# A change to a kernel

A Trainium2 kernel in raw Bass. Each change is traced through the code before it is run; then its result is given, and at the end why.

## The inputs

From the reference program:

~~~python
D_MODEL = 1024
BATCH = 1
SEQ = 256
DEPTH = 2
CHUNK = 64
D_HEAD = 64
QBLOCK = 128
ROPE_THETA = 10000.0
EPS = 1e-6
A_HEADS = 4
A_DV = 2 * D_HEAD
B_HEADS = 8
B_LOOKBACK = 8
B_BAND = (B_LOOKBACK + 1) * CHUNK
B_MAX_REL = 256
B_REL_SIZE = CHUNK + B_MAX_REL
C_HEADS = 4
C_DV = 2 * D_HEAD
N_BRANCH = 3
D_FF = 2816
A_QK = A_HEADS * 2 * D_HEAD
A_V = A_HEADS * A_DV
B_QKV = B_HEADS * D_HEAD
C_QK = C_HEADS * D_HEAD
C_V = C_HEADS * C_DV
SPLITS = (A_QK, A_QK, A_V, B_QKV, B_QKV, B_QKV, C_QK, C_QK, C_V, C_V, N_BRANCH * D_MODEL)
IN_COLS = sum(SPLITS)
DEPTH_2 = 1
GRID_W = 64
CTX_LEN = 256
D_MIX = D_MODEL
F_WIDTH = D_MIX // 4
N_FGROUPS = 4
FGROUP_DIM = F_WIDTH // N_FGROUPS
SSD_WIDTH = D_MIX - F_WIDTH
SSD_HEAD_DIM = 64
SSD_HEADS = SSD_WIDTH // SSD_HEAD_DIM
SSD_GROUPS = 4
HEADS_PER_GROUP = SSD_HEADS // SSD_GROUPS
D_STATE = 128
BC_WIDTH = SSD_GROUPS * D_STATE
CONV_DIM = SSD_WIDTH + 2 * BC_WIDTH
D_CONV = 7
CHUNK_2 = 128
XBC_OFF = F_WIDTH + SSD_WIDTH
def setup_inputs(seed=0):
    out = dict(first_inputs(seed))
    for name, value in second_inputs(seed + 1).items():
        if name != "x":
            out[name + "_2"] = value
    return out
def setup_inputs(seed=0):
    import zlib
    import numpy as np
    out = dict(_drawn_inputs(seed))
    spreads = {}
    factors = {'ffn1_norm': 3.332,
     'a_q_norm': 4.504,
     'a_k_norm': 4.52,
     'a_lambda_q1': 4.159,
     'a_subln': 4.328,
     'b_q_norm': 8.0,
     'b_k_norm': 8.0,
     'c_out_norm': 16.975,
     'ffn2_norm': 4.953,
     'b_ada_2': 13.679,
     'g_post_mix_2': 23.712,
     'g_post_ffn_2': 23.832,
     'conv_b_2': 46.529,
     'd_skip_2': 46.222,
     'g_ssd_2': 23.336,
     'a_lambda_q2': 3.685,
     'b_rel_bias': 3.731,
     'ctx_2': 8.0,
     'c_ctx_2': 7.156,
     'g_pre_mix_2': 7.481,
     'g_pre_ffn_2': 6.224,
     'a_log_2': 3.793}
    for name, (base, spread) in spreads.items():
        noise = np.random.default_rng([zlib.crc32(name.encode()), seed]).standard_normal(out[name].shape)
        drawn = base * np.exp(spread * noise) if base else spread * noise
        out[name] = __import__('jax').numpy.asarray(drawn.astype(out[name].dtype))
    for name, factor in factors.items():
        out[name] = (out[name] * factor).astype(out[name].dtype)
    return out
~~~

## The kernel

This version passes the check below. Parts that the changes do not touch are left out, as marked.

~~~python
import math
from contextlib import ExitStack
import numpy as np
import concourse.bass as bass
from concourse import mybir
F32 = mybir.dt.float32
F32R = mybir.dt.float32r
ALU = mybir.AluOpType
ACT = mybir.ActivationFunctionType
AX = mybir.AxisListType
P = 128
D = 1024
KT = D // P
S = 256
# ... lines 15 to 35 left out
WOUT20 = WIN20 + WIN2_SLABS
FFN30 = WOUT20 + 4
# ... lines 38 to 70 left out
    after = {}
# ... lines 72 to 87 left out
def at_least(eng, sem, n):
    if n > 0:
        eng.wait_ge(sem, n)
# ... lines 91 to 94 left out
        self.eng, self.sem, self.n = eng, sem, 0
    def done(self, ins):
        self.n += 1
        ins.then_inc(self.sem, 1)
        self.eng.wait_ge(self.sem, self.n)
# ... lines 100 to 115 left out
ROW = 64
NH = 12
NG = 4
XC = 6
# ... lines 120 to 125 left out
def build_program(nc, t):
# ... lines 127 to 147 left out
    ident = sb("ident", [P, P])
# ... lines 149 to 185 left out
    hid_hi, hid_lo = ([at(f"hid_{part}{b}", [P, 2, S], F32R, at_b + 2048 * j) for b, at_b in enumerate((c0, base[0]))]
                      for j, part in enumerate(("hi", "lo")))
# ... lines 188 to 219 left out
    def over(name, shape, dtype=F32):
        size = 4 * int(np.prod(shape[1:]))
        spare[0] += size
        return at(name, shape, dtype, spare[0] - size)
    xw0 = spare[0]
# ... lines 225 to 232 stand in the diff
    dft_tok = over("dft_tok", [P, ST, 2, S])
    dft_chan = over("dft_chan", [P, 2, P])
    seg0 = spare[0] = dft0 + 6144
    xw_c1 = over("xw_c1", [P, 2, 768])
    z_t = over("z_t", [P, XC, S])
# ... lines 238 to 246 left out
    cb_t = at("cb_t", [P, NG, S], F32, a0 + 12288)
    b_t = at("b_t", [P, NG, S], F32, a0 + 12288)
# ... lines 249 to 258 left out
    dA_rows = [[at(f"dA_rows{tt}{d}", [P, NH, P], F32, first) for d, first in enumerate(homes)]
               for tt, homes in enumerate(((v0, v0 + 6144), (xw0, dft0)))]
    c_t = at("c_t", [P, NG, S], F32, v0 + 12288)
# ... lines 262 to 274 left out
    seg = [at(f"seg{j}", [P, NH, P], F32, first) for j, first in enumerate((seg0, f0, seg1, seg1 + 6144))]
    u_t = at("u_t", [P, 2, S], F32, f0 + 6144)
# ... lines 277 to 284 left out
    dv, dabs, du, dln, dt_, dA = (tuple(part2(48) for _ in range(2)) for _ in range(6))
# ... lines 286 to 289 left out
    ps = ctx.enter_context(nc.psum_tensor("ps", [P, 8, 512], F32))
    ps_flat = ps[:, :, :].rearrange("p b n -> p (b n)")
    def sem(name):
        return ctx.enter_context(nc.semaphore(name))
# ... lines 294 to 314 left out
        sem(n) for n in ("gate_scaled", "gate_evac", "sig_ready", "hid_ready", "hid_hi_ready", "hid_lo_ready"))
# ... lines 316 to 335 left out
        sem(n) for n in ("csq_ready", "csum_done", "cvar_ready", "crsq_ready", "crs_ready", "cnorm_ready", "cmod_ready"))
# ... lines 337 to 339 left out
    cdt_done, csums_done, h0_ready = (
        sem(n) for n in ("cdt_done", "csums_done", "h0_ready"))
    dt_low, dt_act, a_exp, dA_ready = (sem(n) for n in ("dt_low", "dt_act", "a_exp", "dA_ready"))
    sq2_ready, sum2_done, var2_ready, rsq2_ready = (sem(n) for n in ("sq2_ready", "sum2_done", "var2_ready", "rsq2_ready"))
    hx_hi_ready, hx_lo_ready = sem("hx_hi_ready"), sem("hx_lo_ready")
    proj2_done = sem("proj2_done")
# ... lines 346 to 352 stand in the diff
    wx_ready, xw_ready, hdec_ready, xdt_ready = (sem(n) for n in ("wx_ready", "xw_ready", "hdec_ready", "xdt_ready"))
    states_done, h1_ready = sem("states_done"), sem("h1_ready")
    cb_done, seg_ready, yoff_done, yoff_ready, y_done = (
        sem(n) for n in ("cb_done", "seg_ready", "yoff_done", "yoff_ready", "y_done"))
# ... lines 357 to 367 left out
    def ada_used(eng, count):
        for slot in range(NS):
            at_least(eng, used[slot], max([ADA_PLACE[a] // NS + 1 for a in range(count) if ADA_PLACE[a] % NS == slot] + [0]))
# ... lines 371 to 383 left out
    def _(sp):
# ... lines 385 to 400 left out
        for l in range(DEPTH):
            first = l * LAYER_SLABS
            for pos in range(LAYER_SLABS):
                if l == 0 and pos in (5, FFN20 + 2):
                    at_least(sp, m_ready, 0 if pos == 5 else 2)
                    sp.dma_start(c_rows[:, :, :], t["c_rows"]).then_inc(c_landed, 16)
                if l == 0 and pos == PROJ0 - 5:
                    for dst, src in ((ident, "ident"), (rope_cos, "rope_cos"), (rope_sin, "rope_sin"), (decay, "decay")):
                        sp.dma_start(dst.ap(), t[src]).then_inc(const_landed, 16)
                if pos == (PROJ0 - 3 if l == 0 else 4):
                    at_least(sp, y_ready, 3 * l)
                    sp.dma_start(pv[:, :], t["pv"][l]).then_inc(pv_landed, 16)
                if pos == PROJ0 + 2:
                    at_least(sp, br_evac, 6 * l)
                    sp.dma_start(relbias[:, :, :], t["relbias"][l]).then_inc(bias_landed, 16)
                if l == 0 and pos == FFN20 + 8:
                    for dst, src in ((ctxT, "ctx"), (pc, "pc")):
                        sp.dma_start(dst.ap(), t[src]).then_inc(block2_landed, 16)
                if l == DEPTH - 1 and pos == FFN20 + 8:
                    sp.wait_ge(m_ready, 2 * DEPTH)
                    for dst, src in ((dft_tok, "dft_tok"), (dft_chan, "dft_chan"), (tri, "tri")):
                        sp.dma_start(dst.ap(), t[src]).then_inc(block2_landed, 16)
# ... lines 423 to 425 left out
        for j, (tt, cols) in enumerate(OUT_PIECES):
# ... lines 427 to 430 left out
    def _(pool):
        step = Steps(pool, pool_step)
        def cut_lo(g):
            slot = PLACE[g] % NS
            pool.wait_ge(hi_done[slot], SPLITS[g])
            for c in (slice(0, SLAB // 2), slice(SLAB // 2, SLAB))[1 if g in DT_SLABS else 0:]:
                ins = pool.tensor_tensor(wlo[:, slot, c], raw[:, slot, c], whi[:, slot, c].bitcast(F32), ALU.subtract)
            ins.then_inc(lo_done[slot], 1)
        def per_head(out, x, w):
            form = "p (h d) -> p h d"
            return pool.tensor_tensor(out.rearrange(form, d=64), x.rearrange(form, d=64),
                                      w.unsqueeze(2).to_broadcast([P, NH, 64]), ALU.mult)
# ... lines 443 to 467 left out
        for j in range(N_CTX):
# ... lines 469 to 471 left out
            for h in range(2):
                c = 2 * j + h
                if 1 <= c <= 10:
                    cols = slice(h * S, (h + 1) * S)
                    dst = cxs_t[:, c - 1, :] if c <= XC else cb_t[:, c - 1 - XC, :]
                    ins = pool.tensor_tensor(dst, cpost[:, j % 2, cols], ccex[:, j % 2, cols], ALU.mult)
# ... lines 478 to 480 left out
        for i in range(2):
            for d in range(2):
                ins = per_head(xw_c[i][:, d, :], cxs_tok[:, i, :], wc[:, 24 * i + 12 * d:24 * i + 12 * d + 12])
        ins.then_inc(xw_ready, 1)
        b2 = BLOCK2_0
        cut_lo(b2 + 2)
        pool.wait_ge(hx_lo_ready, 4)
        cut_lo(b2 + 3)
        cut_lo(b2 + 4)
        def silu(j):
            pool.wait_ge(conv_sig, j + 1)
            dst = xs_t[:, j, :] if j < XC else b_t[:, j - XC, :] if j < 10 else c_t[:, j - 10, :]
            pool.tensor_tensor(dst, pre[:, j % 3, :], cex[:, j % 3, :], ALU.mult).then_inc(conv_silu, 1)
        for p in range(5, 10):
            silu(2 * p - 10)
            silu(2 * p - 9)
            if p == 5:
                pool.wait_ge(dA_ready, 2)
            cut_lo(b2 + p)
        silu(10)
        cut_lo(b2 + 10)
# ... lines 502 to 505 left out
        for d in range(2):
            ins = per_head(xw_x[:, d, :], xs_tok[:, d, :], wx[:, 12 * d:12 * d + 12])
        ins.then_inc(xw_ready, 1)
        silu(12)
        pool.wait_ge(h0_ready, 1)
        for d in range(2):
            ins = per_head(hstate[:, d, 1, :], hstate[:, d, 0, :], tail_x[:, 24 + 12 * d:36 + 12 * d])
        ins.then_inc(hdec_ready, 1)
        silu(13)
        for tt in range(ST):
            for d in range(2):
                ins = per_head(xdt[:, tt, d, :], xs_tok[:, tt, :], dt_[1][:, 24 * tt + 12 * d:24 * tt + 12 * d + 12])
        ins.then_inc(xdt_ready, 1)
        for j in range(3):
            if j == 2:
                cut_lo(b2 + WOUT20 + 2)
# ... lines 522 to 524 left out
        cut_lo(b2 + WOUT20 + 3)
        cut_lo(b2 + FFN30)
    @block.scalar
    def _(act):
        step = Steps(act, act_step)
        def cut_hi(g):
# ... lines 531 to 535 left out
            act.activation(whi[:, slot, c], raw[:, slot, c], ACT.Copy).then_inc(hi_done[slot], 1)
        def first_hi(j):
            act.wait_ge(x_landed[j], 32 if j < 3 else 16)
            for k in (2 * j, 2 * j + 1):
                ins = act.activation(h1hi[:, k, :], xT[:, k, :], ACT.Identity, scale=gains_all[:, k:k + 1])
            ins.then_inc(h_hi_ready, 1)
        def first_pieces(j):
            for s in range(2):
                act.wait_ge(piece_landed[s][j], 32 if s == 0 and j in (1, 2) else 16)
                act.activation(piece(whi[:, s, :], j), piece(raw[:, s, :], j), ACT.Copy)\
                   .then_inc(piece_hi if j < 3 else hi_done[s], 1)
        def slab_halves():
            act.wait_ge(half_landed, 16)
            act.activation(whi[:, 2, 0:PART], raw[:, 2, 0:PART], ACT.Copy).then_inc(piece_hi, 1)
            act.wait_ge(landed[2], 16)
            act.activation(whi[:, 2, PART:SLAB], raw[:, 2, PART:SLAB], ACT.Copy).then_inc(hi_done[2], 1)
# ... lines 552 to 562 left out
        def token_rsqrt(n, width):
            act.wait_ge(var_ready, n + 1)
            step.done(act.activation(rsq0[:, 0:width], var[:, 0:width], ACT.Ln))
            act.activation(rsq0[:, 0:width], rsq0[:, 0:width], ACT.Exp, scale=-0.5).then_inc(rsq_ready, 1)
        def softplus_exp(v):
            act.wait_ge(dt_low, 2 * v + 1)
            act.activation(du[v], dabs[v], ACT.Exp, scale=-1.0).then_inc(dt_act, 1)
# ... lines 570 to 572 left out
        def ffn(g0, f):
# ... lines 574 to 576 left out
            def hidden_hi(i):
# ... lines 578 to 580 left out
                act.activation(hid_hi[i % 2][:, :, :], t_hid[:, :], ACT.Copy).then_inc(hid_hi_ready, 1)
            def ctx_half(j):
                return slice(S if j == 0 else 0, S if j == N_CTX - 1 else 2 * S)
            def ctx_conv(i):
# ... lines 585 to 588 left out
                if j is not None:
# ... lines 590 to 594 left out
                    act.activation(cpre[:, j % 2, cols], ps[:, bank, cols], ACT.Copy).then_inc(cpre_evac, 1)
                if i == 1:
                    act.activation(aexp, vec2("a_log"), ACT.Exp).then_inc(a_exp, 1)
# ... lines 598 to 605 left out
            def ctx_tokens(i):
# ... lines 607 to 611 left out
                for h in range(2):
                    c = 2 * j + h
                    if 1 <= c <= 10:
                        q = c - 1 if c <= XC else c - 1 - XC
                        dst = (cxs_tok if c <= XC else cb_tok)[:, :, q * P:(q + 1) * P]
# ... lines 617 to 622 left out
            for i in range(1, FI):
                if f == 3 and i == 8:
                    act.wait_ge(csums_done, 1)
                    act.activation(tail_c, ps[:, 6, 0:48], ACT.Exp).then_inc(tail_ready, 1)
                gate_sigmoid(i)
                if f == 2 and i == 1:
                    act.wait_ge(cvar_ready, 1)
                    step.done(act.activation(crsq[:, :], cvar[:, :], ACT.Ln))
                    act.activation(crsq[:, :], crsq[:, :], ACT.Exp, scale=-0.5).then_inc(crsq_ready, 1)
# ... lines 632 to 649 left out
        for l in range(DEPTH):
# ... lines 651 to 674 left out
            def group(g):
                slab_used(act, m + 2 * g + 1)
                for tt in range(ST):
                    ins = act.activation(group_out[g](tt), ps[:, 2 * (g % 2) + tt, :], ACT.Identity,
                                         scale=rscale[:, S + tt:S + tt + 1])
                ins.then_inc(proj_evac, 1)
            def head_squares(qk, dst, g):
                act.wait_ge(proj_evac, NGRP * l + g)
                act.activation(dst, qk[:, :, :, :].rearrange("p t c n -> p (t c n)"), ACT.Square).then_inc(head_sq, 1)
            def small_rsqrt(k, width):
                act.wait_ge(stats_ready, 4 * l + k + 1)
                step.done(act.activation(small[:, 32:32 + width], small[:, 0:width], ACT.Ln))
                act.activation(small[:, 32:32 + width], small[:, 32:32 + width], ACT.Exp,
                               scale=-0.5).then_inc(stats_rsq, 1)
            def evacuate(stage, dst, banks, first=2048):
                act.wait_ge(att_full, l * NATT + stage + 1)
                act.activation(dst, ps_flat[:, first:first + banks], ACT.Copy).then_inc(att_free, 1)
            def transposed_hi(stage, branch):
                first = Y_AT[branch]
                act.wait_ge(att_full, l * NATT + stage + 1)
                act.activation(yT_hi[:, first:first + 4, :], ps_flat[:, 2048:3072], ACT.Copy).then_inc(yT_hi_ready, 1)
            def exps(k, score):
                act.wait_ge(max_ready, 4 * l + k + 1)
                for h in range(8):
                    ins = act.activation(score[:, h, :], score[:, h, :], ACT.Exp,
# ... lines 700 to 708 left out
            act.activation(small[:, 226:228], small[:, 224:226], ACT.Exp).then_inc(lam_exp, 1)
# ... lines 710 to 785 left out
            for half in range(2):
                act.wait_ge(m_ready, 2 * l + half + 1)
                act.activation(m_hi[:, 4 * half:4 * half + 4, :], merged[:, 4 * half:4 * half + 4, :],
                               ACT.Copy).then_inc(m_hi_ready, 1)
# ... lines 790 to 799 left out
            if l == DEPTH - 1:
                act.wait_ge(cmod_ready, 1)
                slab_used(act, m - 1)
                for j in range(4):
                    c = slice(2 * j, 2 * j + 2)
                    act.activation(hhi[:, c, :], ctxT[:, c, :], ACT.Copy).then_inc(hc_hi_ready, 1)
            token_rsqrt(n + 2, S)
            ffn(m, 2 * l + 1)
        b2 = BLOCK2_0
        def rsqrt2(k):
# ... lines 810 to 813 left out
            else:
# ... lines 815 to 818 left out
                act.activation(rsqa[:, 0:width], ps[:, bank, 0:width], ACT.Ln, scale=1.0 / channels, bias=eps_v[:, :])                   .then_inc(sum_read, 1)
                act.wait_ge(sum_read, k + 1 if k < 3 else k)
            act.activation(rsqa[:, 0:width], rsqa[:, 0:width], ACT.Exp, scale=-0.5).then_inc(rsq2_ready, 1)
        cut_hi(b2 + 2)
# ... lines 823 to 825 left out
        cut_hi(b2 + 3)
        rsqrt2(0)
        cut_hi(b2 + 4)
        for j in range(4):
            for c in range(2):
                k = 2 * j + c
                act.wait_ge(gx_ready, k + 1)
                act.activation(hhi[:, k, :], gx[:, j % 2, c * S:(c + 1) * S], ACT.Identity,
                               bias=mods[:, k, 0:1]).then_inc(hx_hi_ready, 1)
        act.wait_ge(states_done, 1)
        for d in range(2):
# ... lines 837 to 842 stand in the diff
            c = CHUNK_OF["conv", j]
            wait_chunk(act, c)
            at_least(act, conv_silu, j - 2)
            act.activation(pre[:, j % 3, :], ps[:, c % 4, 0:S], ACT.Identity, scale=conv_w[:, j, TAPS // 2:TAPS // 2 + 1],
# ... lines 847 to 853 left out
        def tokens(q):
            act.wait_ge(tok_done, q + 1)
            dst = xs_tok[:, :, 2 * q * P:(2 * q + 2) * P] if q < 3 else b_tok[:, :, 2 * (q - 3) * P:(2 * q - 4) * P]
            act.activation(dst.rearrange("p t (c n) -> p c t n", n=P), ps[:, 6, :].rearrange("p (c t n) -> p c t n", t=ST, n=P),
                           ACT.Copy).then_inc(tok_ready, 1)
# ... lines 859 to 868 stand in the diff
                act.activation(tail_x, ps[:, 7, 128:224], ACT.Exp).then_inc(tail_ready, 1)
            if kind == "dt":
                wait_chunk(act, c)
                act.activation(dtT[:, :], ps[:, c % 4, 0:S], ACT.Copy).then_inc(dtT_ready, 1)
            elif kind == "conv":
                conv_base(j)
                if c == 5:
                    act.wait_ge(dft_done, 1)
                    act.activation(w1[:, :, :], ps_flat[:, 2048:3072], ACT.Copy).then_inc(dft_evac, 1)
                if c in (8, 10, 12, 15, 17):
                    tokens((8, 10, 12, 15, 17).index(c))
                if c in (9, 10, 11, 13, 14, 15):
                    seg_exps((9, 10, 11, 13, 14, 15).index(c))
                if j >= 1:
                    conv_sigmoid(j - 1)
                if j == 1:
                    softplus_exp(1)
                if j == 2:
                    softplus_ln(1)
            else:
                wait_chunk(act, c)
                dst = u_t[:, j, :] if j < 2 else z_t[:, j - 2, :]
                act.activation(dst, ps[:, c % 4, 0:S], ACT.Copy).then_inc(uz_evac, 1)
                if c == 12:
                    tokens(2)
            if c == 7:
                act.wait_ge(dft_done, 2)
                act.activation(u_t[:, :, :], ps[:, 6, :], ACT.Copy).then_inc(dft_evac, 1)
            if c % 2 == 1 and 1 <= c // 2:
                cut_hi(b2 + c // 2 + 4)
# ... lines 899 to 901 left out
        cut_hi(b2 + WOUT20 + 3)
        z_sigmoid(1)
        z_sigmoid(2)
        slab_used(act, b2 + WOUT20 - 1)
        act.activation(hhi[:, 0:2, :], u_t[:, :, :], ACT.Copy).then_inc(ycat_hi_ready, 1)
        for j in range(XC // 2):
            act.wait_ge(y_gated, j + 1)
            act.activation(sq[:, 2 * j:2 * j + 2, :], z_t[:, 2 * j:2 * j + 2, :], ACT.Square).then_inc(sq2_ready, 1)
            for m in (2 * j, 2 * j + 1):
                act.activation(zg[:, m, :], z_t[:, m, :], ACT.Identity, scale=vec2("g_ssd")[:, m:m + 1])
        rsqrt2(1)
        for j, (m, n) in enumerate(NORMED):
            act.wait_ge(y_normed, j + 1)
            act.activation(hhi[:, 2 + m:2 + m + n, :], zg[:, m:m + n, :], ACT.Copy).then_inc(ycat_hi_ready, 1)
        cut_hi(b2 + FFN30)
        def out_gate(k, src):
            act.activation(mix_g[:, k, :], src, ACT.Identity, scale=gmix[:, k:k + 1]).then_inc(out_gated, 1)
        def out_gate_square(k, src):
            act.activation(mix_gsq[:, k, :], src, ACT.Square, scale=gmix[:, k:k + 1]).then_inc(out_gsq, 1)
        for j in range(3):
            slab_used(act, b2 + WOUT20 + j)
# ... lines 923 to 927 left out
            if j == 1:
                cut_hi(b2 + FFN30 + 1)
# ... lines 930 to 933 left out
        slab_used(act, b2 + WOUT20 + 3)
# ... lines 935 to 938 left out
        cut_hi(b2 + FFN30 + 2)
        rsqrt2(3)
        for k in range(KT):
            act.wait_ge(gx_ready, KT + k + 1)
            act.activation(hhi[:, k, :], gx[:, k // 2 % 2, k % 2 * S:(k % 2 + 1) * S], ACT.Identity,
                           bias=mods[:, 3 * KT + k, 0:1]).then_inc(hx_hi_ready, 1)
        cut_hi(b2 + FFN30 + 3)
        ffn(b2 + FFN30, 2 * DEPTH)
        def ffn_gate(k):
            act.activation(gated[:, k, :], ps[:, k // 2, k % 2 * S:(k % 2 + 1) * S], ACT.Identity,
                           scale=gffn[:, k:k + 1]).then_inc(out_gated, 1)
        for j in range(4):
            if j < 3:
                act.wait_ge(acc_done, 3 * 2 * DEPTH + j + 1)
            else:
                slab_used(act, b2 + FFN30 + FFN_SLABS - 1)
# ... lines 955 to 959 left out
        for j in range(2):
            cols = slice(j * D // 2, (j + 1) * D // 2)
            act.wait_ge(out_turned, 3 + j)
            act.activation(x_rows[:, 1, cols], ps_flat[:, cols], ACT.Copy).then_inc(x_turned, 1)
    @block.tensor
    def _(pe):
# ... lines 966 to 975 left out
        LE, GE, GT, LT = (tri[:, j, :] for j in range(4))
        dAc, dAx = ([dA[v][:, 24 * i:24 * i + 24] for i in range(2)] for v in range(2))
# ... lines 978 to 982 left out
        def strips(bank, slot, parts):
            for part in parts:
                for k in range(KT):
                    q = k % 4
                    ins = pe.matmul(ps[32 * q:32 * q + 32, bank, 0:S], raw[:, slot, k * P:k * P + 32], part[:, k, :],
                                    start=(k < 4 and part is parts[0]), stop=(k >= 4 and part is parts[-1]),
# ... lines 989 to 1001 left out
        def ffn(g0, f, n, h_hi, h_lo):
# ... lines 1003 to 1027 left out
            def ctx_first(i):
# ... lines 1029 to 1042 left out
                if i == 8:
                    pe.wait_ge(dA_ready, 1)
# ... lines 1045 to 1052 left out
            def ctx_second(i):
# ... lines 1054 to 1061 left out
                if 0 <= j < N_CTX:
                    pe.wait_ge(cpre_evac, min(i - 1, N_CTX))
                    if i == 8:
                        pe.wait_ge(tail_ready, 1)
                    pe.wait_ge(cconv_silu, j + 1)
                    for h in range(2):
                        c = 2 * j + h
                        if 1 <= c <= 10:
                            src = cxs_t[:, c - 1, :] if c <= XC else cb_t[:, c - 1 - XC, :]
                            for tt in range(ST):
                                ins = pe.transpose(ps[:, bank, h * S + tt * P:h * S + (tt + 1) * P],
                                                   src[:, tt * P:(tt + 1) * P], ident[:, :])
# ... lines 1074 to 1139 left out
        for l in range(DEPTH):
# ... lines 1141 to 1201 left out
            def q_and_k(qk, heads_per_tile_cols):
                return [qk[:, tt, part, c * P:(c + 1) * P] for part in range(2)
# ... lines 1204 to 1346 left out
        b2 = BLOCK2_0
# ... lines 1348 to 1357 left out
        for d in range(2):
            for g in range(NG):
                ins = state(d, g, 4, [(cb_tok[:, i, :], xw_c[i][:, d, :]) for i in range(2)])
        ins.then_inc(states_done, 1)
        def projected(c, ins):
            if c % 2 == 0 and c < 22:
                ins.then_inc(proj2_done, 1)
            else:
                ins.then_inc(used[PLACE[b2 + c // 2] % NS], 1)
        for j in range(4):
# ... lines 1368 to 1371 left out
            if j == 3:
                projected(0, strips(0, PLACE[b2] % NS, (hhi[:, :, :].bitcast(F32), hlo[:, :, :].bitcast(F32))))
            for c in range(1, 4):
                slot = weights(b2 + c // 2) if j == 0 else PLACE[b2 + c // 2] % NS
# ... lines 1376 to 1380 left out
        def projection(c):
            slot = weights(b2 + c // 2)
            before, j = ORDER[c - 4]
            pe.wait_ge({"dt": dtT_ready, "conv": conv_low, "uz": uz_evac}[before], j + 1)
            for k in range(KT):
                ins = block3(ps[:, c % 4, 0:S], slot, (c % 2) * KT + k, hhi[:, k, :], hlo[:, k, :],
                             start=(k == 0), stop=(k == KT - 1))
# ... lines 1388 to 1402 stand in the diff
            at_least(pe, tok_ready, q)
            if q == 0:
                pe.wait_ge(dft_evac, 2)
            for c in range(2):
                j = 2 * q + c
                src = xs_t[:, j, :] if j < XC else b_t[:, j - XC, :]
                for tt in range(ST):
                    ins = pe.transpose(ps[:, 6, (2 * c + tt) * P:(2 * c + tt + 1) * P], src[:, tt * P:(tt + 1) * P], ident[:, :])
            ins.then_inc(tok_done, 1)
        for c in range(4, 23):
            projection(c)
            if c == 4:
                pe.wait_ge(h0_ready, 1)
# ... lines 1416 to 1419 left out
            if c == 8:
                pe.wait_ge(dA_ready, 2)
                f_, b_ = slice(0, 12), slice(12, 24)
                sums = ((GT, dAx[0][:, f_]), (LT, dAx[1][:, b_]), (ones[:, :], dAx[0][:, f_]), (ones[:, :], dAx[1][:, b_]),
                        (LE, dAx[0][:, f_]), (GE, dAx[0][:, b_]), (LE, dAx[1][:, f_]), (GE, dAx[1][:, b_]))
                for q, (lhs, rhs) in enumerate(sums):
                    ins = pe.matmul(ps[:, 7, 128 + 12 * q:140 + 12 * q], lhs, rhs, start=True, stop=True)
                ins.then_inc(sums_done, 1)
# ... lines 1428 to 1435 stand in the diff
                pe.wait_ge(h0_ready, 1)
                for tt in range(ST):
                    for ch in range(2):
                        ins = pe.matmul(ps[:, 4 + tt, ch * S:(ch + 1) * S], u_t[:, ch, tt * P:(tt + 1) * P], dft_chan[:, :, :],
                                        start=True, stop=True)
                ins.then_inc(dft_done, 1)
            if c == 7:
                pe.wait_ge(dft_evac, 1)
                for ch in range(2):
                    for tt in range(ST):
                        for part in range(2):
                            ins = pe.matmul(ps[:, 6, ch * S:(ch + 1) * S],
                                            w1[:, tt, ch * S + part * P:ch * S + (part + 1) * P], dft_tok[:, tt, part, :],
                                            start=(tt == 0 and part == 0), stop=(tt == 1 and part == 1))
                ins.then_inc(dft_done, 1)
            if c == 20:
                pe.wait_ge(tok_ready, 5)
                pe.wait_ge(xw_ready, 2)
                pe.wait_ge(seg_exp, 6)
                for d in range(2):
                    for g in range(NG):
# ... lines 1457 to 1460 left out
        def carried(e):
            tt, d = e // 2, e % 2
            at_least(pe, yoff_ready, e)
            for g in range(NG):
# ... lines 1465 to 1467 left out
        def turned(e):
            tt = e // 2
            pe.wait_ge(yoff_ready, e + 1)
            for m in range(XC):
                pe.matmul(ps_flat[:, m * S + tt * P:m * S + (tt + 1) * P], yoff[:, e % 2, m * P:(m + 1) * P], ident[:, :],
                          start=(e == 0 and m % 2 == 0), stop=False, skip_group_check=True)
        def within(e):
            tt, d = e // 2, e % 2
            pe.wait_ge(seg_ready, e + 1)
            for h in range(NH):
                out = ps[64 * (h % 2):64 * (h % 2) + 64, h // 4, (h // 2 % 2) * S + tt * P:(h // 2 % 2) * S + (tt + 1) * P]
                ins = pe.matmul(out, xdt[:, tt, d, 64 * h:64 * h + 64], seg[e][:, h, :], start=False, stop=(d == 1),
# ... lines 1480 to 1483 left out
        for tt in range(ST):
            for g in range(NG):
# ... lines 1486 to 1501 left out
        def wout(q, first, last):
            slot = weights(b2 + WOUT20 + q) if first == 0 else PLACE[b2 + WOUT20 + q] % NS
# ... lines 1504 to 1539 left out
        def turn(src, tt, first, last):
            start = {(0, 0): 2048, (0, 1): 3072, (1, 0): 1024, (1, 1): 0}[tt, int(src is xT)]
            for k in range(first, last):
                if src is gated:
                    pe.wait_ge(out_gated, KT + k + 1)
                ins = pe.transpose(ps_flat[:, start + k * P:start + (k + 1) * P], src[:, k, tt * P:(tt + 1) * P], ident[:, :])
# ... lines 1546 to 1563 left out
    def _(dve):
        step = Steps(dve, dve_step)
        done = step.done
        def tt_(out, a, b, op):
            return dve.tensor_tensor(out, a, b, op)
# ... lines 1569 to 1572 left out
        def cut_lo(g):
            if N_SLABS <= g < CTX0:
                return
            slot = PLACE[g] % NS
            dve.wait_ge(hi_done[slot], SPLITS[g])
            c = slice(PART if g in DT_SLABS else 0, SLAB)
            tt_(wlo[:, slot, c], raw[:, slot, c], whi[:, slot, c].bitcast(F32), ALU.subtract).then_inc(lo_done[slot], 1)
# ... lines 1580 to 1629 left out
        b_ada = vec2("b_ada").unsqueeze(2)
# ... lines 1631 to 1633 left out
        def modulation(first, last, count, width):
# ... lines 1635 to 1637 left out
            done(tt_(mods[:, m, 0:width], mods_raw[:, m, 0:width], b_ada[:, m, :].to_broadcast([P, last - first, width]), ALU.add))
        def dt_value(v, src):
            t24 = "p (t n) -> p t n"
            done(tt_(dv[v].rearrange(t24, n=24), src.rearrange(t24, n=24), vec2("dt_bias").unsqueeze(1).to_broadcast([P, 2, 24]),
# ... lines 1642 to 1646 left out
        def dt_final(v):
# ... lines 1648 to 1658 left out
            dve.scalar_tensor_tensor(dA[v].rearrange(t24, n=24), dt_[v].rearrange(t24, n=24), -1.0,
                                     aexp.unsqueeze(1).to_broadcast([P, 2, 24]), ALU.mult, ALU.mult).then_inc(dA_ready, 1)
        def ctx_conv(j, h):
            c = 2 * j + h
            if 1 <= c <= 10:
# ... lines 1664 to 1666 left out
                at_least(dve, cconv_silu, j - 1)
                src, dst = cpre[:, j % 2, cols], cpost[:, j % 2, cols]
                done(dve.tensor_scalar(dst, src, conv_w[:, q, mid:mid + 1], conv_b[:, q:q + 1], ALU.mult, ALU.add))
                for d in (-3, -2, -1, 1, 2, 3):
                    lo, hi = max(0, -d), S - max(0, d)
                    done(dve.scalar_tensor_tensor(dst[:, lo:hi], src[:, lo + d:hi + d], conv_w[:, q, mid + d:mid + d + 1],
                                                  dst[:, lo:hi], ALU.mult, ALU.add))
                ins = dve.tensor_scalar(ccex[:, j % 2, cols], dst, LOWEST, None, ALU.max)
                if h == 1 or c == 10:
                    ins.then_inc(cconv_low, 1)
        def ffn(g0, f):
            r2b = rscale[:, 0:S].unsqueeze(1).to_broadcast([P, 2, S])
# ... lines 1679 to 1704 left out
            for i in range(1, FI):
# ... lines 1706 to 1728 left out
                if f == 2 and i == 2:
                    modulation(0, 2 * KT, ADA_BEFORE[2], 2)
                    done(dve.tensor_scalar(amix[:, :, :], mods[:, KT:2 * KT, :], 1.0, None, ALU.add))
                    done(tt_(amix[:, :, :], amix[:, :, :], vec2("g_pre_mix").unsqueeze(2).to_broadcast([P, KT, 2]), ALU.mult))
                    dve.wait_ge(crsq_ready, 1)
                    newton(cvar[:, :], crsq[:, :], cstep[:, :], crs[:, :]).then_inc(crs_ready, 1)
                if f == 2 and i == 3:
                    done(tt_(sel[:, :], ident[:, 0:32], ident[:, 32:64], ALU.add))
                    done(tt_(sel[:, :], sel[:, :], ident[:, 64:96], ALU.add))
                    tt_(sel[:, :], sel[:, :], ident[:, 96:128], ALU.add)
# ... lines 1739 to 1745 left out
                if f == 3 and i == 5:
                    dt_final(0)
                if f == 3 and i == 8:
                    dve.wait_ge(tail_ready, 1)
# ... lines 1750 to 1757 stand in the diff
                    tt_(gmix, mods[:, 2 * KT:3 * KT, 0], vec2("g_post_mix"), ALU.mult)
                    done(tt_(gffn, mods[:, 5 * KT:6 * KT, 0], vec2("g_post_ffn"), ALU.mult))
        def first_pieces(j):
            for s in range(2):
# ... lines 1762 to 1778 left out
        for l in range(DEPTH):
# ... lines 1780 to 1812 left out
            for part in range(2):
                d = slice(part * HD, (part + 1) * HD)
                tt_(cosg[:, :, part, :], rope_cos[:, :, :], vec("a_qk")[:, d].unsqueeze(1).to_broadcast([P, ST, HD]), ALU.mult)
                ins = tt_(sing[:, :, part, :], rope_sin[:, :, :],
                          vec("a_qk_swapped")[:, d].unsqueeze(1).to_broadcast([P, ST, HD]), ALU.mult)
# ... lines 1818 to 1822 left out
            def small_rsqrt(k, width, scale):
                dve.wait_ge(step.sem, step.n)
                dve.tensor_scalar(small[:, 0:width], small[:, 0:width], scale, EPS, ALU.mult, ALU.add)\
# ... lines 1826 to 1829 left out
            def head_norm(k, qk, squares):
# ... lines 1831 to 1835 left out
                done(tt_(heads, heads, small[:, 96:128].unsqueeze(2).to_broadcast([P, 32, HD]), ALU.mult))
            def rope(qk, tt, heads, cos, sin):
# ... lines 1838 to 1841 left out
                for part in range(parts):
                    bc = lambda tab, d0: tab(part)[:, d0:d0 + 32].unsqueeze(1).to_broadcast([P, heads, 32])
                    full = cos(part).unsqueeze(1).to_broadcast([P, heads, HD])
                    tt_(a4[:, part], x4[:, part], full, ALU.mult)
                    tt_(b4[:, part, :, 0:32], x4[:, part, :, 32:64], bc(sin, 0), ALU.mult)
                    ins = tt_(b4[:, part, :, 32:64], x4[:, part, :, 0:32], bc(sin, 32), ALU.mult)
# ... lines 1848 to 1862 left out
            for tt in range(ST):
                x4 = qkB[:, tt, :, :].rearrange("p c (h d) -> p c h d", d=HD)
                g4 = vec("b_qk").rearrange("p (c d) -> p c d", c=2).unsqueeze(2).to_broadcast([P, 2, 8, HD])
# ... lines 1866 to 1896 left out
            both = ((score1, 192), (score0, 200))
            for score, r in both:
# ... lines 1899 to 1903 left out
            for score, r in both:
# ... lines 1905 to 1910 left out
            def head_out(k, y, squares):
# ... lines 1912 to 1916 left out
                done(tt_(heads, heads, small[:, 96:104].unsqueeze(2).to_broadcast([P, 8, P]), ALU.mult))
            def gate_scale(k):
                slab_used(dve, m + GATE0 - PROJ0 + k)
                r2b = rscale[:, 0:S].unsqueeze(1).to_broadcast([P, 2, S])
# ... lines 1921 to 1930 left out
            def b_weights(k, score, keys):
# ... lines 1932 to 1934 left out
                tt_(score, score, r.unsqueeze(2).to_broadcast([P, 8, keys]), ALU.mult).then_inc(w_ready, 1)
# ... lines 1936 to 1939 left out
            tt_(ya4, ya4, vec("subln").unsqueeze(1).to_broadcast([P, 8, P]), ALU.mult).then_inc(y_ready, 1)
# ... lines 1941 to 1979 left out
            co = vec("c_out").unsqueeze(1).to_broadcast([P, ST, 512])
# ... lines 1981 to 1990 left out
            for q in range(6):
                branch, half = q // 2, q % 2
                slab_used(dve, m + BR0 - PROJ0 + q)
                part = ps_flat[:, (1 - half) * 1024:(2 - half) * 1024]
                g = gate_sig[:, branch * KT + 4 * half:branch * KT + 4 * half + 4, :].rearrange("p a b -> p (a b)")
                mg = merged[:, 4 * half:4 * half + 4, :].rearrange("p a b -> p (a b)")
                if branch == 0:
                    tt_(mg, part, g, ALU.mult).then_inc(br_evac, 1)
                else:
                    tt_(g, part, g, ALU.mult).then_inc(br_evac, 1)
# ... lines 2001 to 2037 left out
        b2 = BLOCK2_0
        update = add_ffn(DEPTH * LAYER_SLABS - FFN_SLABS, 2 * DEPTH - 1)
        for j in range(4):
            update(j)
        def norm2_start(k, bank, channels, width=S):
# ... lines 2043 to 2049 left out
        def norm2(k, bank, channels, width=S):
# ... lines 2051 to 2076 left out
        def conv(j):
            dve.wait_ge(base_ready, j + 1)
            bank = CHUNK_OF["conv", j] % 4
            src, dst = (v.rearrange("p (r n) -> p r n", n=ROW) for v in (ps[:, bank, 0:S], pre[:, j % 3, :]))
            for d in (-3, -2, -1, 1, 2, 3):
                lo, hi = max(0, -d), ROW - max(0, d)
                ins = dve.scalar_tensor_tensor(dst[:, :, lo:hi], src[:, :, lo + d:hi + d], conv_w[:, j, mid + d:mid + d + 1],
                                               dst[:, :, lo:hi], ALU.mult, ALU.add)
                done(ins)
            tt_(cex[:, j % 3, :], pre[:, j % 3, :], ps[:, bank, 511:512].to_broadcast([P, S]), ALU.max).then_inc(conv_low, 1)
        def z_clamp(j):
            dve.wait_ge(uz_evac, 2 * j + 4)
            at_least(dve, z_silu, j)
            dve.tensor_scalar(zex[:, :, :], z_t[:, 2 * j:2 * j + 2, :], LOWEST, None, ALU.max).then_inc(z_low, 1)
        for j in range(NCONV):
# ... lines 2092 to 2097 left out
            if j == 2:
                dt_final(1)
                dve.wait_ge(dA_ready, 2)
            if j in (3, 6):
                tt = int(j == 6)
# ... lines 2103 to 2111 stand in the diff
                for d in range(2):
                    c = slice(12 * d, 12 * d + 12)
                    ins = tt_(wx[:, c], tail_x[:, c], dt_[1][:, 36 * d:36 * d + 12], ALU.mult)
                ins.then_inc(wx_ready, 1)
            if j == 12:
                z_clamp(0)
        cut_lo(b2 + 11)
        dve.wait_ge(states_done, 2)
        dve.wait_ge(hdec_ready, 1)
        for d in range(2):
            h1 = hstate[:, d, 1, :].rearrange("p (g n) -> p g n", n=192)
            src = ps[:, 4 + 2 * d:6 + 2 * d, :].rearrange("p b (g n) -> p (b g) n", n=S)[:, :, 0:192]
            ins = tt_(h1, h1, src, ALU.add)
# ... lines 2125 to 2136 stand in the diff
            tt_(yoff[:, e % 2, :].rearrange("p (b h n) -> p b h n", b=2, n=64), ps[:, 6:8, 0:384].rearrange(form, n=64),
                tail_x[:, 48 + 12 * e:60 + 12 * e].rearrange("p (b h) -> p b h", b=2).unsqueeze(3).to_broadcast([P, 2, 6, 64]),
                ALU.mult).then_inc(yoff_ready, 1)
        def ycat_low(j, first, src):
            dve.wait_ge(ycat_hi_ready, j + 1)
# ... lines 2142 to 2156 stand in the diff
                ins = dve.scalar_tensor_tensor(xs_t[:, m, :], xs_t[:, m, :], vec2("d_skip")[:, m:m + 1],
                                               ps_flat[:, m * S:(m + 1) * S], ALU.mult, ALU.add)
            done(ins)
            dve.wait_ge(z_silu, j + 1)
# ... lines 2161 to 2164 left out
        def y_norm(j):
            m, n = NORMED[j]
            y = zg[:, m:m + n, :]
            tt_(y, y, r2[:, :].unsqueeze(1).to_broadcast([P, n, S]), ALU.mult).then_inc(y_normed, 1)
        def y_low(j):
            m, n = NORMED[j]
            ycat_low(j + 1, 2 + m, zg[:, m:m + n, :])
# ... lines 2172 to 2201 left out
        def mix_scale(j):
            g = mix_g[:, 2 * j:2 * j + 2, :]
            return tt_(g, g, r2[:, :].unsqueeze(1).to_broadcast([P, 2, S]), ALU.mult)
# ... lines 2205 to 2237 left out
        for j, (tt, cols) in enumerate(OUT_PIECES):
            dve.wait_ge(out_turned, (2, 5, 6)[j])
            at_least(dve, x_turned, j)
# ... lines 2241 to 2287 left out
def lay_out(a):
# ... lines 2289 to 2325 left out
    scale = 1.0 / math.sqrt(S * 64)
    out["dft_chan"] = np.stack([np.kron(np.eye(2), np.cos(ch)) * scale, np.kron(np.eye(2), -np.sin(ch)) * scale],
                               axis=1).astype(f)
    row, col = np.arange(P)[:, None], np.arange(P)[None, :]
    out["tri"] = np.stack([row <= col, row >= col, row > col, row < col], axis=1).astype(f)
# ... lines 2331 to 2338 left out
    out["ident"] = np.eye(P, dtype=f)
# ... lines 2340 to 2354 left out
~~~

## The check

Each version is built for the chip and then run in the instruction-level simulator with its race detector on. The run must end, and the outputs must be finite and agree with the reference within bounds. A version can fail by a data race, a semaphore race, a deadlock, NaN or inf, wrong values, a read of memory that it has not written, or a refusal by the build. The simulator fills memory that was never written with NaN and refuses most reads of bytes that still belong to an earlier tile. The race detector takes semaphore waits and drains, with what follows from them, as order. Queue order serves between TensorE's matmuls and transposes, except in the row-tile case below; on another engine it does not order a compute instruction's write after an earlier compute instruction's read, whatever the distance. It also counts as data races, when nothing orders them, two engines on one PSUM bank and 32-partition quadrant, reads included; two matmuls from different row tiles of one tiling mode into one bank and quadrant; and two Pool instructions in which different Q7 cores both read or both write the same 16 partitions, the cores being counted from each operand's start partition. A wait on an engine's compute instruction covers its earlier compute instructions. Most reads of SBUF or PSUM bytes last written under another tensor's name are refused, padding included.

## Change 1, to the kernel above

~~~diff
--- before.py
+++ after.py
@@ -225,8 +225,6 @@
     xw_c0 = over("xw_c0", [P, 2, 768])
     xw_x = at("xw_x", [P, 2, 768], F32, xw0)
     yoff = at("yoff", [P, 2, 768], F32, xw0)
-    ident_r = over("ident_r", [P, P], F32R)
-    mask_r = over("mask_r", [P, 2, P], F32R)
     spare[0] = g0 + 8192
     tri = over("tri", [P, 4, P])
     dft0 = spare[0]
@@ -346,7 +344,7 @@
     dtT_ready, dt_tok_done = sem("dtT_ready"), sem("dt_tok_done")
     base_ready, conv_low, conv_sig, conv_silu = (sem(n) for n in ("base_ready", "conv_low", "conv_sig", "conv_silu"))
     uz_evac, z_low, z_sig, z_silu = sem("uz_evac"), sem("z_low"), sem("z_sig"), sem("z_silu")
-    masks_ready, sums_done, rows_ready, tail_ready = (sem(n) for n in ("masks_ready", "sums_done", "rows_ready", "tail_ready"))
+    tri_ready, sums_done, rows_ready, tail_ready = (sem(n) for n in ("tri_ready", "sums_done", "rows_ready", "tail_ready"))
     seg_done, seg_exp = sem("seg_done"), sem("seg_exp")
     dft_done, dft_evac = sem("dft_done"), sem("dft_evac")
     tok_done, tok_ready = sem("tok_done"), sem("tok_ready")
@@ -837,6 +835,8 @@
             src = ps[:, 4 + 2 * d:6 + 2 * d, :].rearrange("p b (g n) -> p (b g) n", n=S)[:, :, 0:192]
             ins = act.activation(hstate[:, d, 0, :].rearrange("p (g n) -> p g n", n=192), src, ACT.Copy)
         ins.then_inc(h0_ready, 1)
+        act.wait_ge(h0_ready, 1)
+        act.activation(ps[:, 7, S:2 * S], tri[:, 0:2, :].rearrange("p d n -> p (d n)"), ACT.Copy).then_inc(tri_ready, 1)
         conv_w = vec2("conv_w").rearrange("p (c k) -> p c k", k=TAPS)
         conv_b = vec2("conv_b")
         def conv_base(j):
@@ -859,10 +859,8 @@
         def seg_exps(v):
             tt, n = v // 3, v % 3
             act.wait_ge(seg_done, v + 1)
-            for d in range(2):
-                ins = act.activation(seg[2 * tt + d][:, 4 * n:4 * n + 4, :], ps[:, 4 + d, :].rearrange("p (h n) -> p h n", n=P),
-                                     ACT.Exp)
-            ins.then_inc(seg_exp, 1)
+            act.activation(seg[2 * tt + 1][:, 4 * n:4 * n + 4, :], ps[:, 4 + v % 2, :].rearrange("p (h n) -> p h n", n=P),
+                           ACT.Exp).then_inc(seg_exp, 1)
         for c, (kind, j) in enumerate(ORDER):
             if c == 9:
                 act.wait_ge(sums_done, 1)
@@ -1388,15 +1386,12 @@
             projected(c, ins)
         def segments(v):
             n = v % 3
-            at_least(pe, seg_exp, v)
+            at_least(pe, seg_exp, v - 1)
             tt = v // 3
             pe.wait_ge(rows_ready, tt + 1)
             for d, between in enumerate((GT, LT)):
-                pe.matmul(ps[:, 4 + d, :].rearrange("p (h n) -> p h n", n=P), between, dA_rows[tt][d][:, 4 * n:4 * n + 4, :],
-                          start=True, stop=False)
-            for d in range(2):
-                out = ps[:, 4 + d, :].rearrange("p (h n) -> p h n", n=P)
-                ins = pe.matmul(out, ident_r[:, :], mask_r[:, d, :].unsqueeze(1).to_broadcast([P, 4, P]), start=False, stop=True)
+                ins = pe.matmul(ps[:, 4 + v % 2, :].rearrange("p (h n) -> p h n", n=P), between,
+                                dA_rows[tt][d][:, 4 * n:4 * n + 4, :], start=(d == 0), stop=(d == 1))
             ins.then_inc(seg_done, 1)
         def tokens(q):
             pe.wait_ge(conv_silu, 2 * q + 2)
@@ -1428,8 +1423,6 @@
             if c in (8, 10, 12, 15, 17):
                 tokens((8, 10, 12, 15, 17).index(c))
             if c in (9, 10, 11, 13, 14, 15):
-                if c == 9:
-                    pe.wait_ge(masks_ready, 1)
                 segments((9, 10, 11, 13, 14, 15).index(c))
             if c == 5:
                 pe.wait_ge(uz_evac, 2)
@@ -1750,8 +1743,6 @@
                     tt_(wc, tail_c, dt_[0], ALU.mult).then_inc(wx_ready, 1)
                 if f == 3 and i == 9:
                     dve.wait_ge(block2_landed, 16 * 5)
-                    dve.tensor_copy(ident_r[:, :], ident[:, :])
-                    dve.tensor_scalar(mask_r[:, :, :], tri[:, 2:4, :], -2.0 ** 100, None, ALU.mult).then_inc(masks_ready, 1)
                     modulation(2 * KT, 6 * KT, N_ADA, 1)
                     done(dve.tensor_scalar(affn, mods[:, 4 * KT:5 * KT, 0], 1.0, None, ALU.add))
                     tt_(affn, affn, vec2("g_pre_ffn"), ALU.mult)
@@ -2103,9 +2094,10 @@
                 if tt:
                     dve.wait_ge(states_done, 1)
                     dve.wait_ge(dft_done, 2)
+                dve.wait_ge(tri_ready, 1)
                 for d in range(2):
                     per_head = dA[1][:, 24 * tt + 12 * d:24 * tt + 12 * d + 12].unsqueeze(2).to_broadcast([P, NH, P])
-                    ins = tt_(dA_rows[tt][d][:, :, :], tri[:, d, :].unsqueeze(1).to_broadcast([P, NH, P]), per_head, ALU.mult)
+                    ins = tt_(dA_rows[tt][d][:, :, :], ps[:, 7, S + d * P:S + (d + 1) * P].unsqueeze(1).to_broadcast([P, NH, P]), per_head, ALU.mult)
                 ins.then_inc(rows_ready, 1)
             if j == 7:
                 dve.wait_ge(tail_ready, 2)
@@ -2125,12 +2117,14 @@
         ins.then_inc(h1_ready, 1)
         cut_lo(b2 + WOUT20)
         def within_weights(e):
-            tt = e // 2
-            s4 = seg[e][:, :, :].rearrange("p (g r) n -> p g r n", r=3)
+            tt, d = e // 2, e % 2
+            dst, both = (seg[j][:, :, :].rearrange("p (g r) n -> p g r n", r=3) for j in (e, 2 * tt + 1))
+            cb, part = (ps[:, bank, :].rearrange("p (g n) -> p g n", n=P) for bank in (4 + tt, 4 + tt if d else 3))
             dve.wait_ge(cb_done, 1)
+            at_least(dve, seg_ready, e)
+            done(tt_(part, cb, tri[:, d, :].unsqueeze(1).to_broadcast([P, NG, P]), ALU.mult))
             dve.wait_ge(seg_exp, 3 * tt + 3)
-            tt_(s4, s4, ps[:, 4 + tt, :].rearrange("p (g n) -> p g n", n=P).unsqueeze(2).to_broadcast([P, NG, 3, P]),
-                ALU.mult).then_inc(seg_ready, 1)
+            tt_(dst, both, part.unsqueeze(2).to_broadcast([P, NG, 3, P]), ALU.mult).then_inc(seg_ready, 1)
         def carried_scale(e):
             dve.wait_ge(yoff_done, e + 1)
             form = "p b (h n) -> p b h n"
@@ -2142,15 +2136,15 @@
             k = slice(first, first + src.shape[1])
             tt_(hlo[:, k, :], src, hhi[:, k, :].bitcast(F32), ALU.subtract).then_inc(ycat_lo_ready, 1)
         for e in range(4):
-            if e == 3:
-                ycat_low(0, 0, u_t[:, :, :])
             carried_scale(e)
             within_weights(e)
             if e == 0:
                 z_clamp(1)
-                cut_lo(b2 + WOUT20 + 1)
             if e == 1:
                 z_clamp(2)
+            if e == 2:
+                cut_lo(b2 + WOUT20 + 1)
+        ycat_low(0, 0, u_t[:, :, :])
         for j in range(XC // 2):
             dve.wait_ge(y_done, j + 1)
             for m in (2 * j, 2 * j + 1):
~~~

### Trace

1. Hunks in order.
 - Layout: `ident_r` and `mask_r` are dropped; `spare[0] = g0 + 8192` follows.
 - Semaphores: `masks_ready` becomes `tri_ready`.
 - ACT: after `h0_ready`, `tri[:, 0:2]` is copied to `ps[:, 7, S:2 * S]`, bank 7 columns 256-511, all partitions.
 - ACT `seg_exps`: one exp per v, from bank 4 + v%2 into `seg[2 * tt + 1]`.
 - PE `segments`: two accumulating matmuls into one bank; the wait drops to `seg_exp` v - 1.
 - PE: the `masks_ready` wait goes. DVE: its producers go.
 - DVE `dA_rows`: waits `tri_ready` and reads the masks from bank 7.
 - DVE `within_weights`: masks `cb` into bank 3 or bank 4 + tt, then multiplies by the shared exp.
 - DVE: `ycat_low(0)` and `cut_lo(b2 + WOUT20 + 1)` move later.

2. Layout: does anything shift? `spare[0]` is reset to `g0 + 8192` on the next line, so `tri` and later tensors stay where they were. No `masks_ready` wait remains after the PE hunk. Closed.

3. Arithmetic: can one sum serve both directions? The d = 0 term has k > row and k <= col, nonzero only for col > row. The d = 1 term has k < row and k >= col, nonzero only for col < row. The sum therefore holds each direction in its own triangle and 0 on the diagonal. `within_weights` multiplies `cb` by `tri[:, d]` (row <= col or row >= col), the complement of the removed `tri[:, 2:4]` mask. `start=(d == 0)` opens the group and `stop=(d == 1)` ends it. The values agree.

4. `segments` bank reuse: v = 0, 1, 2 use banks 4, 5, 4. At v = 2 PE waits `seg_exp` >= 1, so the exp of v = 0 has read bank 4. At v = 5 it waits 4, so v = 3 has left bank 5. For the first trips, `tokens(0)` at c = 8 waits `dft_evac` 2, after ACT took `w1` from banks 4-5. Closed.

5. Bank 7 write: could the ACT copy meet PE at c = 4, where PE also waits `h0_ready`? `projection(4)` first waits on ORDER[0]. Chunk 0 is the 32-column strip, "dt", so that wait is `dtT_ready` 1. ACT increments it inside its chunk loop, behind the tri copy on the same engine, and a wait on a compute instruction covers that engine's earlier compute instructions. PE from c = 4 on is after the copy. Closed on that side.

6. Does later work erase columns 256-511? The c = 8 sums write `ps[:, 7, 128 + 12 * q:140 + 12 * q]`, columns 128-223, with `start=True`. The Trainium skill's PSUM page says the first matmul of a group clears bits over the bank, not data, so the masks survive. The states at c = 20 rewrite bank 7, but `segments(5)` at c = 15 already waited `rows_ready` 2. The values survive.

7. Who else touches bank 7 while DVE reads it? The DVE read at j = 3 is `ps[:, 7, S + d * P:S + (d + 1) * P]`, both d. PE at c = 8 runs `pe.wait_ge(dA_ready, 2)` and then eight matmuls into bank 7. `dA_ready` reaches 2 from `dt_final(1)` at DVE j = 2, one trip before the read. So the PE wait does not put its writes after the read. Does DVE wait for the sums? In the printed j = 3 block the only wait is `tri_ready`, an ACT event before the chunk loop. For tt = 1 the extra waits are `states_done` 1 and `dft_done` 2, given at c = 7 or earlier.

8. Could `conv(3)` order it indirectly, through `base_ready` 4? That would need chunk conv 3 to come after c = 8 on PE. ORDER is left out, but the printed lines bound it. `tokens(0)` on ACT stands in the conv branch at c = 8, and ACT takes `tokens(2)` at c = 12 in the uz branch, so c = 8 is a conv chunk: `tokens(0)` has no other place. It waits `tok_done` 1, which on PE needs `conv_silu` 2, hence `conv_sigmoid(1)`, issued in ACT's trip for conv 2 after that trip's `tokens` call. If conv 2 were c = 8, ACT would block on itself in the passing version. So conv 2 is before c = 8 and conv 3 is at c <= 8.

9. `conv_base(3)` therefore needs no PE work later than the projection of chunk 8, and the sums are issued after `projection(8)`. ACT's own `act.wait_ge(sums_done, 1)` stands at c = 9, later than `conv_base(3)`. `base_ready` 4 thus does not imply `sums_done`. Lines 2092 to 2097 are left out; no printed wait there or elsewhere orders the pair, and the passing code needed none, since its read was of SBUF `tri`.

10. Is the pair a fault although columns 128-223 and 256-511 are disjoint? The PSUM page says a PE write and a VectorE read on the same bank and quadrant collide even at disjoint columns. The check counts that pair as a race. All four quadrants are shared. After `dA_ready` 2 the two engines proceed independently: PE with `sums`, DVE with the j = 3 rows.

11. ACT adds a second pair: at c = 9 it reads `ps[:, 7, 128:224]` for `tail_x` after `sums_done`, while DVE may be reading bank 7 for the rows of j = 3 or, depending on ORDER, j = 6. The first DVE use of `tail_ready` 2 is at j = 7. ACT's read and the j = 3 read have no wait between them either, and reads count.

12. `within_weights`: at e = 0 `part` is bank 3, at e = 1 it is bank 4 over `cb` itself, at e = 2 bank 3, at e = 3 bank 5. Each instruction has one PSUM input, which the PSUM page allows. `seg[1]` is read at e = 0 into `seg[0]`, then overwritten in place at e = 1 after `at_least(dve, seg_ready, e)`. That wait also covers reuse of bank 3 at e = 2. The y matmuls write banks 0-2. The last chunk in bank 3 is c = 19; whether all its readers are ordered is partly in left-out lines.

13. `ycat_low(0)` now follows e = 3, but `within(e)` waits only `seg_ready` e + 1. Moving `cut_lo(b2 + WOUT20 + 1)` to e = 2 shows no printed cycle. No fault found there.

14. The arithmetic, bank rotation and layout hold. The weak point is bank 7: DVE's j = 3 mask read against the PE sums, both released by `dA_ready` 2 and unordered in the printed lines, with ACT's tail read as a second pair. The race detector should report a PSUM bank conflict before any value is compared.

Verdict before the run: it fails with a data race (chance of passing: 7 in 100).

### Result

The version failed with a data race.

~~~text
PsumBankConflict: PSUM bank conflict (core 0): DVE READ(ps) and the earlier PE WRITE(ps) both use PSUM bank 7, partitions 0-31, and nothing orders them: the earlier instruction is PE instruction #10298 and engine DVE is only synchronized with PE instructions through #10234.
Prior Instruction I-13835 :  PE Matmult out=[dt.float32@ps_set+3796:[[4096, 128], [1, 12]]] in=[dt.float32@small2_157_set+588:[[1000, 128], [1, 12]], dt.float32@tri_123_set+128:[[512, 128], [1, 128]]] start_tensor_calc=True stop_tensor_calc=True tile_size=(128, 128) tile_position=(0, 0)  update:S[sums_done]++1
Current Instruction I-18515 : DVE TensorTensor wait:S[tri_ready]>=1 out=[dt.float32@dA_rows00_144_set:[[1536, 128], [1, 1536]]] in=[dt.float32@ps_set+3840:[[4096, 128], [0, 12], [1, 128]], dt.float32@small2_157_set+552:[[1000, 128], [1, 12], [0, 128]]] op=AluOpType.mult 
~~~

## Trying a fix

Step 7 found it: the message's PE write is the last `sums` matmul (#10298, bank 7); the DVE read is the `dA_rows00` product, synchronized only through #10234. The `sums` need `rows_ready` 1, which also orders step 11's tail read; step 12's bank 3 reuse likely needs `uz_evac` 8.

~~~diff
--- before.py
+++ after.py
@@ -1415,4 +1415,5 @@
             if c == 8:
                 pe.wait_ge(dA_ready, 2)
+                pe.wait_ge(rows_ready, 1)
                 f_, b_ = slice(0, 12), slice(12, 24)
                 sums = ((GT, dAx[0][:, f_]), (LT, dAx[1][:, b_]), (ones[:, :], dAx[0][:, f_]), (ones[:, :], dAx[1][:, b_]),
@@ -2095,4 +2096,5 @@
                     dve.wait_ge(states_done, 1)
                     dve.wait_ge(dft_done, 2)
+                    dve.wait_ge(tail_ready, 2)
                 dve.wait_ge(tri_ready, 1)
                 for d in range(2):
@@ -2122,4 +2124,5 @@
             cb, part = (ps[:, bank, :].rearrange("p (g n) -> p g n", n=P) for bank in (4 + tt, 4 + tt if d else 3))
             dve.wait_ge(cb_done, 1)
+            dve.wait_ge(uz_evac, 8)
             at_least(dve, seg_ready, e)
             done(tt_(part, cb, tri[:, d, :].unsqueeze(1).to_broadcast([P, NG, P]), ALU.mult))
~~~

Bank 7 then goes from the j = 3 rows to the sums, to ACT's tail read, to the j = 6 rows. No cycle shows: the first rows need conv 3, whose chunk is at most 8 and is projected before the new PE wait. `uz_evac` 8 needs only ACT's chunk loop. Left-out waits could still close a cycle, and a later conflict in banks 3 to 5 may have been hidden. Chance of passing: 72 in 100.

The patched version passed the check.

The passing run confirms that `rows_ready` 1 before the `sums` closes the bank 7 race without a deadlock; it is a cure, though not run on a chip. It gives up the overlap of the sums with the first rows. The wait on `uz_evac` 8 rests on left-out lines, and neither it nor the wait on `tail_ready` 2 was tested alone. "needs only ACT's chunk loop" leaves out that this loop itself waits for PE, for one at `act.wait_ge(sums_done, 1)`.

## Why change 1 failed

The check's rule decides: two engines on one PSUM bank and quadrant need an order, even at disjoint columns. Before the change, DVE read `tri` from SBUF, so its row building never touched bank 7.

A chip can be harmed: the Trainium skill's PSUM page measures a TensorE write against a VectorE read in one bank and quadrant raising `PSUM_COLLISION` and spoiling the read. No chip run of this kernel is given.

The trace in hindsight. The forecast before the first run was right, and step 7 decided it. Step 8 bounded the left-out `ORDER` from printed lines, and step 9 left DVE lines 2092 to 2097 open; the message settles that doubt, since DVE's synchronization with PE stops short of the last of the sums.

Step 11's other case, the rows of j = 6, can be ruled out. PE's wait for `uz_evac` 2 at c = 5 puts two uz chunks at c <= 5, and chunk 0 is dt, so at most six of chunks 0 to 8 are conv chunks and conv 6 is at c >= 9. ACT issues the tail read at the head of its trip c = 9, before `conv_base(6)`, and `conv(6)`, whose left-out call must stand in lines 2092 to 2097 above the rows, waits for `base_ready` 7. So the added wait on `tail_ready` 2 repeats an order already there.

Step 11's "have no wait between them either" is unproven: `conv_sigmoid(j - 1)` before c = 9 may wait on DVE work after j = 3, depending on `ORDER`. No run settles it. In the patched version the sums follow the first rows and ACT's tail read follows the sums, so that pair is ordered either way.

Step 12 left bank 3 to unprinted lines. The patched version adds a wait there, so its pass does not tell whether the order was missing.

To carry over. When an operand moves from SBUF into unused columns of a PSUM bank, list every other engine's access to that whole bank and quadrant, and find what orders each (a wait, a drain, or what follows from them) against the new write and every new read.
